# A change to a kernel

A Trainium2 kernel in raw Bass. Each change is traced through the code before it is run; then its result is given, and at the end why.

## The inputs

From the reference program:

~~~python
D_MODEL = 1024
BATCH = 1
SEQ = 1024
DEPTH = 1
DEC_BATCH = 8
DEC_SEQ = 4
PAST_LEN = 8192
PAGE_SIZE = 128
SSM_D_INNER = 1536
SSM_HEAD_DIM = 64
SSM_HEADS = SSM_D_INNER // SSM_HEAD_DIM
SSM_GROUPS = 4
SSM_HEADS_PER_GROUP = SSM_HEADS // SSM_GROUPS
SSM_STATE = 128
SSM_CONV = 4
SSM_CHUNK = 128
SSM_CONV_DIM = SSM_D_INNER + 2 * SSM_GROUPS * SSM_STATE
GM_WIDTH = 512
GM_GROUPS = 4
GM_GROUP_DIM = GM_WIDTH // GM_GROUPS
GM_CHUNK = 128
IN_DIM = SSM_D_INNER + SSM_CONV_DIM + SSM_HEADS + 2 * GM_WIDTH
MEM_LEN = 256
MEM_HEADS = 4
MEM_HEAD_DIM = D_MODEL // MEM_HEADS
MOE_GROUPS = 4
MOE_EXPERTS_PER_GROUP = 4
MOE_EXPERTS = MOE_GROUPS * MOE_EXPERTS_PER_GROUP
MOE_TOP_K = 2
MOE_D_FF = 512
MOE_BLOCK = 128
NORM_EPS = 1e-6
kernel_name = 'hybrid_ssd_gmlp_hmoe_decode_step'
~~~

The reference program's inputs, by name, type and shape:

~~~text
x_prompt: float32 [1, 1024, 1024]
x_sample: float32 [8, 4, 1024]
mem_prompt: float32 [1, 256, 1024]
state_ssm: float32 [1, 8, 24, 64, 128]
state_conv: float32 [1, 8, 3, 2560]
cache_mem_k: float32 [1, 8, 256, 4, 256]
cache_mem_v: float32 [1, 8, 256, 4, 256]
norm_mix: float32 [1, 1024]
w_in: float32 [1, 1024, 5144]
conv_w: float32 [1, 4, 2560]
conv_b: float32 [1, 2560]
dt_bias: float32 [1, 24]
a_log: float32 [1, 24]
d_skip: float32 [1, 24]
ssm_norm: float32 [1, 1536]
w_a_proj: float32 [1, 1536, 1024]
gm_ln_g: float32 [1, 512]
gm_ln_b: float32 [1, 512]
gm_ws: float32 [1, 4, 128, 128]
gm_bs: float32 [1, 4, 128]
w_b_proj: float32 [1, 512, 1024]
w_gate: float32 [1, 1024, 2048]
b_gate: float32 [1, 2048]
w_out: float32 [1, 1024, 1024]
norm_mem: float32 [1, 1024]
norm_memkv: float32 [1, 1024]
w_mem_q: float32 [1, 1024, 1024]
w_mem_k: float32 [1, 1024, 1024]
w_mem_v: float32 [1, 1024, 1024]
w_mem_o: float32 [1, 1024, 1024]
norm_ffn: float32 [1, 1024]
w_router_group: float32 [1, 1024, 4]
b_router_group: float32 [1, 4]
w_router_expert: float32 [1, 1024, 16]
b_router_expert: float32 [1, 4, 4]
w_expert_gate: float32 [1, 16, 1024, 512]
w_expert_up: float32 [1, 16, 1024, 512]
w_expert_down: float32 [1, 16, 512, 1024]
norm_final: float32 [1024]
~~~

## The kernel

This version passes the check below. Parts that the changes do not touch are left out, as marked.

~~~python
from contextlib import ExitStack
import numpy as np
import concourse.bass as bass
import concourse.mybir as mybir
from concourse.alu_op_type import AluOpType as ALU
ACT = mybir.ActivationFunctionType
AX = mybir.AxisListType.X
F32 = mybir.dt.float32
I32 = mybir.dt.int32
U32 = mybir.dt.uint32
F32R = mybir.dt.float32r
P = 128
BANK = 512
D = 1024
SEQ = 1024
NB, LS = 8, 4
NS = NB * LS
T = SEQ + NS
NC = SEQ // P
NT = NC + 1
# ... lines 21 to 34 left out
NE = NG * EPG
FF = 512
FK = FF // P
EPS = 1e-6
# ... lines 39 to 47 left out
    def __init__(self, eng, sem, base=0):
        self.eng, self.sem, self.base, self.n = eng, sem, base, 0
# ... lines 50 to 60 left out
        self.ctx = ExitStack()
        self.names, self.sems, self.n_out = [], [], 0
    def sb(self, name, shape, dt=F32, ctx=None):
        if name in self.names:
            name = f"{name}_{len(self.names)}"
        self.names.append(name)
        return (ctx or self.ctx).enter_context(self.nc.sbuf_tensor(name, list(shape), dt))
# ... lines 68 to 70 left out
    def alias(self, name, shape, at):
        return self.nc.alloc_sbuf_tensor_at(name, list(shape), F32R, offset=at)
    def alias32(self, name, shape, at):
        return self.nc.alloc_sbuf_tensor_at(name, list(shape), F32, offset=at)
# ... lines 75 to 77 left out
    def sem(self, name):
        s = self.nc.alloc_semaphore(name)
        self.sems.append(s)
        return s
    def keep_busy(self, bank, n):
        for _ in range(n):
            self.nc.tensor.matmul(self.psum[:, bank, 0:P], self.ident[:], self.ident[:], start=True, stop=True)
# ... lines 85 to 97 left out
    ps = g.psum
# ... lines 99 to 128 left out
def stage_norm(g, tag, x, gain, dst, tiles, x_dram=None):
    nc, ps = g.nc, g.psum
# ... lines 131 to 135 left out
        ss = g.sb("n_ss", [P, tiles], ctx=ctx)
        ms = g.sb("n_ms", [P, tiles], ctx=ctx)
        rstd = g.sb("n_rstd", [P, tiles], ctx=ctx)
        s_x = g.sem(tag + "_x_loaded")
        s_zero = g.sem(tag + "_x_padded")
        s_sq = g.sem(tag + "_squares")
        s_ms = g.sem(tag + "_means")
# ... lines 143 to 198 left out
    nc.tensor.matmul(out, ah, w_h, start=start, stop=False)
    nc.tensor.matmul(out, ah, w_l, start=False, stop=False)
    return nc.tensor.matmul(out, al, w_h, start=False, stop=stop)
# ... lines 202 to 204 left out
        self.s_w = [g.sem(f"t_w_loaded{i}") for i in range(2)]
        self.w_in = g.d["w_in"][0].rearrange("(k p) n -> p k n", p=P)
    def load(self, sp, q, col):
        sp.dma_start(self.w[:, q], self.w_in[:, :, col]).then_inc(self.s_w[q], 16)
# ... lines 209 to 215 left out
        self.s_x = [g.sem(f"r_x_loaded{i}") for i in range(self.RING)]
# ... lines 217 to 230 left out
        for name, at in VEC.items():
# ... lines 232 to 237 left out
        for dst, name in ((g.dtb[:], "dt_bias"), (g.dskip[:], "d_skip"), (g.lng[:], "gm_ln_g"),
                          (g.lnb[:], "gm_ln_b"), (g.bs[:].rearrange("p g t -> p (g t)"), "gm_bs")):
# ... lines 240 to 242 left out
        src = d["x_prompt"][0][t * P:(t + 1) * P, :] if t < NC else d["x_sample"].rearrange("b t n -> (b t) n")
        sp.dma_start(self.x[0:src.shape[0], q, :], src).then_inc(self.s_x[q], 16)
    def load(self, sp):
        self.load_x(sp, 0)
        sp.dma_start(self.gain, self.g.flat["norm_mix"].partition_broadcast(P)).then_inc(self.s_gain, 16)
        for p in range(DK // 2):
            sp.dma_start(self.w[:, 0, 2 * p:2 * p + 2, :], self.w_in[:, 2 * p:2 * p + 2, COL_V:COL_V + BANK]
                         ).then_inc(self.s_w0[p], 16)
        for t in range(1, self.RING):
            self.load_x(sp, t)
def stage_rows(g, first):
    nc, ps = g.nc, g.psum
# ... lines 255 to 259 left out
    with ExitStack() as ctx:
        wh = g.sb("r_w_high", [P, DK, BANK], F32R, ctx=ctx)
        wl = g.sb("r_w_low", [P, DK, BANK], F32R, ctx=ctx)
# ... lines 263 to 266 left out
        junk = zs[:, 0:2, :].rearrange("p b n -> p (b n)")
# ... lines 268 to 275 left out
        ah, al = g.acs_parts
        s_at, s_ahr, s_alr, s_ast = (g.sem("r_acs_" + n) for n in ("turned", "high", "low", "stored"))
        s_sq, s_ms, s_xr, s_xn, s_tr, s_xz = (g.sem("r_x_" + n) for n in (
            "squared", "mean", "rstd", "normed", "turned", "padded"))
        s_w = [g.sem(f"r_w_loaded{i}") for i in range(2)]
# ... lines 281 to 295 left out
        s_hh, s_hl = g.sem("r_act_high"), g.sem("r_act_low")
        s_wh, s_wl, s_wf = g.sem("r_w_high_ready"), g.sem("r_w_low_ready"), g.sem("r_w_parts_used")
        s_dh, s_dl = g.sem("r_wdt_high_ready"), g.sem("r_wdt_low_ready")
        s_vt, s_stt, s_ve, s_aexp = g.sem("r_vec_turned"), g.sem("r_state_turned"), g.sem("r_vec_read"), g.sem("r_alog_exp")
        s_hr, s_vs = g.sem("r_sample_raw"), g.sem("r_sample_v_stored")
        PW, VB = 4, 5
# ... lines 302 to 475 left out
            def square(t):
                act.wait_ge(first.s_x[t % RING], 16 * (t // RING + 1))
                if t:
                    act.wait_ge(s_sq, t)
                nc.scalar.activation(junk, x[:, t % RING, :], ACT.Square, accum_out=xs[:, t:t + 1]).then_inc(s_sq, 1)
# ... lines 481 to 546 left out
            def normed(t):
                dve.wait_ge(s_xr, t + 1)
                nc.vector.scalar_tensor_tensor(x[:, t % RING, :], x[:, t % RING, :], xs[:, t:t + 1], gr,
                                               ALU.mult, ALU.mult).then_inc(s_xn, 1)
# ... lines 551 to 654 left out
    nc, ps = g.nc, g.psum
# ... lines 656 to 658 left out
        w, s_w = first.w, first.s_w
        wh = g.sb("t_w_high", [P, 2, DK, P], F32R, ctx=ctx)
        wl = g.sb("t_w_low", [P, 2, DK, P], F32R, ctx=ctx)
# ... lines 662 to 670 left out
        s_wh, s_wl = g.sem("t_w_high_ready"), g.sem("t_w_low_ready")
# ... lines 672 to 898 left out
def stage_ssd(g):
    nc, ps = g.nc, g.psum
    hh, hl = g.hT_high, g.hT_low
    w_gate = g.d["w_gate"][0].rearrange("(k p) n -> p k n", p=P)
    XW = R * HD
# ... lines 904 to 922 left out
        y = g.sb("s_y", [P, 2, XW], ctx=ctx)
# ... lines 924 to 926 left out
        junk = g.sb("s_junk", [P, XW], ctx=ctx)
        h = g.sb("s_h", [P, G, XW], ctx=ctx)
        ss = g.sb("s_ss", [P, G], ctx=ctx)
        rs = g.sb("s_rs", [P, G], ctx=ctx)
        wh = g.sb("s_w_high", [P, 2, DK, P], F32R, ctx=ctx)
        wl = g.sb("s_w_low", [P, 2, DK, P], F32R, ctx=ctx)
# ... lines 933 to 935 left out
        s_dl = [g.sem(f"s_sums_loaded{i}") for i in range(2)]
# ... lines 937 to 939 left out
        s_xr, s_e, s_ss, s_yn, s_ye = (g.sem("s_" + x) for x in (
            "x_rows", "exp", "squares", "y_normed", "yT_written"))
        s_mn, s_cbm, s_att, s_y1, s_y2, s_h = (g.sem("s_" + x) for x in (
            "differences_clamped", "cb_masked", "att", "y1", "y2", "h_updated"))
        s_xdd, s_hd, s_y3, s_yz, s_ms, s_rs = (g.sem("s_" + x) for x in (
            "xdd", "h_decayed", "y3", "yz", "mean", "rstd"))
        s_ht, s_ho = g.sem("s_h_turned"), g.sem("s_h_rows_ready")
        s_w = [g.sem(f"s_w_loaded{i}") for i in range(2)]
        s_wh, s_wl = g.sem("s_w_high_ready"), g.sem("s_w_low_ready")
# ... lines 949 to 970 left out
            def load(c, gg):
                x = g.x_scr[c].rearrange("p f t -> p f t")
                sp.dma_start(xin[:, gg, 0:3, :], x[:, 3 * gg:3 * gg + 3, :]).then_inc(s_in[gg], 16)
                sp.dma_start(xin[:, gg, 3:5, :], x[:, XF + gg:CF:G, :]).then_inc(s_in[gg], 16)
# ... lines 975 to 1264 left out
def stage_ssd_sample(g, merge):
    nc, ps, c = g.nc, g.psum, NC
    XW = R * HD
    gain = VEC["ssm_norm"]
    RING, OUTS, PT = 5, 3, 3
    h_in = g.d["state_ssm"][0].rearrange("b (h e) p n -> h (e p) b n", e=P // HD)
    h_out = g.out["ssm_s"].rearrange("b (f p) n -> f p b n", p=P)
    XR, BR, XG, CB, AC, TA, YO, YD = 0, 3, 4, 5, 6, 7, 4, 7
# ... lines 1273 to 1296 left out
        junk = g.sb("q_junk", [P, XW], ctx=ctx)
        ss = g.sb("q_ss", [P, 1], ctx=ctx)
# ... lines 1299 to 1312 left out
        s_y, s_sq, s_ms, s_rs, s_yn, s_yt = (g.sem("q_" + x) for x in (
            "y_chain", "squares", "mean", "rstd", "y_normed", "y_turned"))
# ... lines 1315 to 1317 left out
            def load(u):
                sp.dma_start(h0[:, u % RING], h_in[u]).then_inc(s_h0[u % RING], 16)
# ... lines 1320 to 1522 left out
class MergeIn:
    KT = XF + GMF
    KS = (slice(XF, KT), slice(0, XF))
    def __init__(self, g, at):
        self.g, self.at = g, at
        self.w = g.alias32("m_w", [P, self.KT, P], at)
        self.s_w = [g.sem(f"m_w_loaded{i}") for i in range(2)]
        self.s_yb = [g.sem(f"q_prompt_y_loaded{i}") for i in range(3)]
        self.s_ho = [g.sem(f"q_h_stored{i}") for i in range(3)]
        self.src = [g.d[n][0].rearrange("(k p) n -> p k n", p=P) for n in ("w_b_proj", "w_a_proj")]
    def load(self, sp, f, q):
        sp.dma_start(self.w[:, self.KS[q]], self.src[q][:, :, bass.ds(f * P, P)]).then_inc(self.s_w[q], 16)
def stage_merge(g, first, query_w):
    nc, ps, d = g.nc, g.psum, g.d
    yh, yl = g.y_parts
    uh, ul = g.u_parts
    KT, KS = first.KT, first.KS
# ... lines 1540 to 1542 left out
        wh = g.sb("m_w_high", [P, KT, P], F32R, ctx=ctx)
        wl = g.sb("m_w_low", [P, KT, P], F32R, ctx=ctx)
        gt = g.sb("m_gates", [P, 2, T], ctx=ctx)
        mo = g.sb("m_out", [P, 2, T], ctx=ctx)
        s_w, s_yb, s_ho = first.s_w, first.s_yb, first.s_ho
# ... lines 1548 to 1550 left out
        s_wh, s_wl = g.sem("m_w_high_ready"), g.sem("m_w_low_ready")
# ... lines 1552 to 1671 left out
def stage_out_query(g, x, x_dram, w, qT, qT_at, kv_at, mem):
    nc, ps, d = g.nc, g.psum, g.d
    wv = d["w_out"][0].rearrange("(k p) n -> p k n", p=P)
    wq = d["w_mem_q"][0].rearrange("(k p) n -> p k n", p=P)
    PW, AP_, MB, TB = 4, 3, 4, 6
    TPP = NT // AP_
    QC = P // NS
    with ExitStack() as ctx:
        wh = g.alias("v_w_high", [P, DK, BANK], qT_at + DK * BANK * 4)
        wl = g.alias("v_w_low", [P, DK, BANK], kv_at)
        act_T, al = g.R1T, g.R1_low
        ah = g.sb("v_act_high", [P, DK, T], F32R, ctx=ctx)
        xn = g.sb("v_xn", [P, 2, D], ctx=ctx)
        gr = g.sb("v_gain", [P, D], ctx=ctx)
        ss = g.sb("v_squares", [P, NT], ctx=ctx)
# ... lines 1687 to 1690 left out
        s_w = [[g.sem(f"v_w_loaded{j}_{p}") for p in range(PW)] for j in range(2)]
        s_x, s_gr = g.sem("v_x_loaded"), g.sem("v_gain_loaded")
# ... lines 1693 to 1695 left out
        s_z, s_az, s_mm, s_ad, s_ah, s_al, s_wh, s_wl, s_wf = (g.sem("v_" + n) for n in (
            "x_padded", "act_padded", "product", "added", "act_high", "act_low", "w_high", "w_low", "w_parts_used"))
        s_sq, s_ms, s_rs, s_xn, s_tr, s_hh, s_hl = (g.sem("v_" + n) for n in (
            "squared", "mean", "rstd", "normed", "turned", "h_high", "h_low"))
# ... lines 1700 to 1841 left out
            def square(c):
                act.wait_ge(s_ad, order(1, c) + 1)
                if c >= 2:
                    act.wait_ge(s_tr, c - 1)
                nc.scalar.activation(xn[:, c % 2, :], x[:, c, :], ACT.Square, accum_out=ss[:, c:c + 1]).then_inc(s_sq, 1)
            def h_high(c):
                act.wait_ge(s_tr, c + 1)
                nc.scalar.activation(ah[:, :, cols(c)], turned(c), ACT.Copy).then_inc(s_hh, 1)
# ... lines 1850 to 1904 left out
            def normed(c):
                dve.wait_ge(s_rs, c + 1)
                nc.vector.scalar_tensor_tensor(xn[:, c % 2, :], x[:, c, :], ss[:, c:c + 1], gr[:],
                                               ALU.mult, ALU.mult).then_inc(s_xn, 1)
# ... lines 1909 to 1954 left out
        self.rows = g.alias32("km_rows", [P, MT, D], rows_at)
# ... lines 1956 to 1958 left out
        self.s_gr, self.s_w = g.sem("k_gain_loaded"), g.sem("k_first_w_loaded")
        self.s_sq, self.s_ms, self.s_rs, self.s_xn = (g.sem("k_" + x) for x in ("squared", "mean", "rstd", "normed"))
    def load(self, sp):
        d = self.g.d
        for t in range(MT):
            sp.dma_start(self.rows[:, t, :], d["mem_prompt"][0][t * P:(t + 1) * P, :]).then_inc(self.s_mem[t], 16)
        sp.dma_start(self.gain, self.g.flat["norm_memkv"].partition_broadcast(P)).then_inc(self.s_gr, 16)
        wk = d["w_mem_k"][0].rearrange("(k p) n -> p k n", p=P)
        for p in range(self.EARLY):
            sp.dma_start(self.w[:, p], wk[:, 2 * p:2 * p + 2, 0:BANK]).then_inc(self.s_w, 16)
def stage_memory(g, kT, vr, first):
    nc, ps, d = g.nc, g.psum, g.d
    wkv = [d[n][0].rearrange("(k p) n -> p k n", p=P) for n in ("w_mem_k", "w_mem_v")]
    KT, PB, RING, PW = 0, 4, 4, 4
# ... lines 1973 to 2019 left out
            def product(n):
                j, t = n // MT, n % MT
                pe.wait_ge(s_ml, min(n + 1, MT))
                if n >= 4:
                    pe.wait_ge(s_ev, n - 3)
                for k in range(DK):
                    if t == 0 and k % 2 == 0:
                        pe.wait_ge(s_wl, PW * j + k // 2 + 1)
                    mm = matmul3(nc, ps[:, PB + n % 4, :], mh[:, k, t * P:(t + 1) * P], ml_[:, k, t * P:(t + 1) * P],
                                 wh[:, j % 2, k, :], wl[:, j % 2, k, :], k == 0, k == DK - 1)
                mm.then_inc(s_mm, 1)
# ... lines 2031 to 2094 left out
def stage_attention(g, qT, kT, vr, oT, mem_o):
# ... lines 2096 to 2100 left out
    with ExitStack() as ctx:
# ... lines 2102 to 2125 left out
            def load(ring, src, n, sem):
                sp.dma_start(ring[:, n % 2], src[n].rearrange("(t p) n -> p t n", p=P)).then_inc(sem[n % 2], 16)
# ... lines 2128 to 2235 left out
        def _(act):
            def exp(m):
                for i in range(2):
# ... lines 2239 to 2241 left out
                    nc.scalar.activation(pr[:, m % 2, i, :], ps[:, S + m % 2, i * ML:(i + 1) * ML], ACT.Exp,
                                         bias=nb[:, m % 2, i:i + 1], scale=SCALE,
                                         accum_out=sm[:, m % 2, i:i + 1]).then_inc(s_e, 1)
# ... lines 2245 to 2254 left out
            def sample_exp(n):
                act.wait_ge(t_nb, n + 1)
                nc.scalar.activation(prs[:], ps[:, SS, 0:ML], ACT.Exp, bias=st[:, 1:2], scale=SCALE,
                                     accum_out=st[:, 2:3]).then_inc(t_e, 1)
# ... lines 2259 to 2270 left out
        def _(dve):
# ... lines 2272 to 2277 left out
            def normed(m):
                q = m % 2
                dve.wait_ge(s_e, 2 * m + 2)
                nc.vector.reciprocal(ri[:, q, :], sm[:, q, :]).then_inc(s_ri, 1)
                dve.wait_ge(s_ri, m + 1)
                nc.vector.tensor_tensor(pr[:, q], pr[:, q], last(ri[:, q, :], ML), ALU.mult).then_inc(s_pn, 1)
# ... lines 2284 to 2332 left out
def stage_o_router(g, act_T, w, x, m):
    nc, ps, d = g.nc, g.psum, g.d
    NR = NG + NE
    PW, MB, TQ, LG, PR, CN, TB = 4, 4, 4, 6, 7, 0, 1
# ... lines 2337 to 2341 left out
    with ExitStack() as ctx:
        wh = g.sb("o_w_high", [P, DK, BANK], F32R, ctx=ctx)
        wl = g.sb("o_w_low", [P, DK, BANK], F32R, ctx=ctx)
        ah = g.sb("o_act_high", [P, DK, TP], F32R, ctx=ctx)
        al = g.R1_low
# ... lines 2347 to 2349 left out
        ss = g.sb("o_ss", [P, NT], ctx=ctx)
# ... lines 2351 to 2375 left out
        dst = g.sb("o_dest", [P, 2, NT], ctx=ctx)
# ... lines 2377 to 2392 left out
        s_gr, s_w, s_xst = g.sem("o_gain_loaded"), g.sem("o_w_loaded"), [g.sem(f"o_xg_stored{i}") for i in range(2)]
        s_res = [g.sem(f"o_residual_stored{i}") for i in range(NT)]
        s_mm, s_ad, s_ah, s_al, s_wh, s_wl, s_wf = (g.sem("o_" + n) for n in (
            "product", "added", "act_high", "act_low", "w_high", "w_low", "w_parts_used"))
        s_sq, s_ms, s_rstd, s_xg = g.sem("o_squares"), g.sem("o_means"), g.sem("o_rstd_ready"), g.sem("o_xg_ready")
        s_tr, s_ha, s_hd, s_lt = g.sem("o_turned"), g.sem("o_hT_even"), g.sem("o_hT_odd"), g.sem("o_tile_logits")
        s_c, s_c2, s_v, s_x, s_p, s_pr, s_tb, s_oh = (g.sem("o_" + n) for n in (
# ... lines 2400 to 2456 left out
        def _(pe):
# ... lines 2458 to 2465 left out
            def product(j, c):
# ... lines 2467 to 2540 left out
        def _(act):
# ... lines 2542 to 2549 left out
            def square(t):
                act.wait_ge(s_ad, NT + t + 1)
                if t >= 2:
                    act.wait_ge(s_tr, t - 1)
                    act.wait_ge(s_xst[t % 2], 16 * (t // 2))
                nc.scalar.activation(xg[:, t % 2, :], x[:, t, :], ACT.Square, accum_out=ss[:, t:t + 1]).then_inc(s_sq, 1)
# ... lines 2556 to 2578 left out
        def _(dve):
# ... lines 2580 to 2598 left out
            def normed(t):
                dve.wait_ge(s_rstd, t + 1)
                nc.vector.scalar_tensor_tensor(xg[:, t % 2, :], x[:, t, :], ss[:, t:t + 1], gr[:],
                                               ALU.mult, ALU.mult).then_inc(s_xg, 1)
# ... lines 2603 to 2728 left out
PC = DK * FF // 2
PIECES = 6
GU = 4
DW = PIECES - GU
def place_pieces(g):
# ... lines 2734 to 2736 left out
    g.pieces = g.big[:, 0:PIECES * PC].rearrange("p (q n) -> p q n", n=PC)
    g.s_piece = [g.sem(f"e_piece_loaded{i}") for i in range(PIECES)]
    def load_piece(sp, e, p):
        half, kt = p % 2, (DK, DK, FK)[p // 2] // 2
        src = weights[p // 2][e][:, half * kt:(half + 1) * kt, :]
        sp.dma_start(g.pieces[:, p, :].rearrange("p (k n) -> p k n", k=kt), src).then_inc(g.s_piece[p], 16)
    g.load_piece = load_piece
# ... lines 2744 to 2750 stand in the diff
        wl = g.sb("e_w_low", [P, PIECES, PC], F32R, ctx=ctx)
        tab = m.tab
        idx = g.sb("e_idx", [P, 1], U32, ctx=ctx)
        rows = g.sb("e_rows", [P, 1], U32, ctx=ctx)
        xb = g.sb("e_x", [P, D], ctx=ctx)
        xh = g.sb("e_xT_high", [P, DK, P], F32R, ctx=ctx)
        xl = g.sb("e_xT_low", [P, DK, P], F32R, ctx=ctx)
        sg = g.sb("e_silu", [P, FF], ctx=ctx)
        hh = g.sb("e_h", [P, FF], ctx=ctx)
        hth = g.sb("e_hT_high", [P, FK, P], F32R, ctx=ctx)
        htl = g.sb("e_hT_low", [P, FK, P], F32R, ctx=ctx)
        ob = g.sb("e_out", [P, D], ctx=ctx)
# ... lines 2763 to 2783 stand in the diff
        s_x = g.sem("e_x_gathered")
        s_wh, s_wl, s_dh, s_dl, s_xt, s_xh, s_xl, s_g, s_u, s_sg, s_h, s_ht, s_hh, s_hl, s_dn, s_oc, s_o, s_of = (
            g.sem("e_" + x) for x in (
                "w_high", "w_low", "down_high", "down_low", "x_turned", "x_high", "x_low", "gate", "up", "silu",
                "h", "h_turned", "h_high", "h_low", "down", "out_copied", "out_stored", "out_free"))
        block = ctx.enter_context(nc.Block("experts"))
        def rows_of(c):
            return P if c < NC else NS
        def start(eng, e):
            return eng.value_load(m.start[0:1, bass.ds(e, 1)], min_val=0, max_val=NBLK)
        def more(eng, e):
            return eng.value_load(m.more[0:1, bass.ds(e, 1)], min_val=0, max_val=NBLK)
# ... lines 2796 to 2813 stand in the diff
                for p in pieces:
                    if p < GU:
                        sp.wait_ge(s_wl, (e - 1) * GU + p + 1)
                    else:
                        sp.wait_ge(s_dl, (e - 1) * DW + p - GU + 1)
                    g.load_piece(sp, e, p)
            load(1, range(GU))
# ... lines 2821 to 2837 stand in the diff
                pool.wait_ge(s_xt, b + 1)
                pool.sem_inc(s_go, 1)
                nc.gpsimd.tensor_copy(idx[:], tab[:, bass.ds(b, 1)]).then_inc(s_ix, 1)
                pool.wait_ge(s_ix, b + 1)
                pool.sem_inc(s_go, 1)
                nc.gpsimd.indirect_dma_start(
                    out=xb[:], out_offset=None, in_=g.h_scr,
                    in_offset=bass.IndirectOffsetOnAxis(ap=idx[:, 0:1], axis=0)).then_inc(s_x, 16)
            def finish(b):
# ... lines 2847 to 2851 left out
                nc.gpsimd.indirect_dma_start(
                    out=g.res_scr, out_offset=bass.IndirectOffsetOnAxis(ap=rows[:, 0:1], axis=0),
                    in_=ob[:], in_offset=None, compute_op=ALU.add).then_inc(s_o, 16)
                pool.wait_ge(s_o, b * 16 + 16)
                pool.sem_inc(s_of, 1)
            for b in range(3):
# ... lines 2858 to 2915 stand in the diff
            pe.sem_inc(s_xt, 1)
            def turn(b):
                pe.wait_ge(s_x, b * 16 + 16)
                pe.wait_ge(s_xl, b)
                for k in range(DK):
# ... lines 2921 to 2933 stand in the diff
                return mm
            def hidden(e, b):
                pe.wait_ge(s_xl, b + 1)
                pe.wait_ge(s_sg, b)
                product(GA, xh, xl, 0, DK, FF, 0, lambda i: pe.wait_ge(s_wl, e * GU + 1 + i)).then_inc(s_g, 1)
                pe.wait_ge(s_h, b)
                product(UP, xh, xl, 2, DK, FF, 0, lambda i: pe.wait_ge(s_wl, e * GU + 3 + i)).then_inc(s_u, 1)
                turn(b + 1)
            def down(e, b):
                pe.wait_ge(s_hl, b + 1)
                pe.wait_ge(s_oc, b)
# ... lines 2945 to 2979 stand in the diff
                return nc.scalar.activation(dst, src, ACT.Copy)
            def turned(b):
                act.wait_ge(s_xt, b + 2)
                act.wait_ge(s_u, b)
                copy_(xh[:].rearrange("p k t -> p (k t)"), flat(ps[:, X:X + 2, :])).then_inc(s_xh, 1)
# ... lines 2985 to 2990 left out
            def silu(b):
                act.wait_ge(s_g, b + 1)
                act.wait_ge(s_h, b)
                nc.scalar.activation(sg[:], ps[:, GA, :], ACT.Silu).then_inc(s_sg, 1)
            def h_high(b):
                act.wait_ge(s_ht, b + 1)
                act.wait_ge(s_dn, b)
                copy_(hth[:].rearrange("p k t -> p (k t)"), ps[:, HT, :]).then_inc(s_hh, 1)
            def down_parts(e):
# ... lines 3000 to 3029 stand in the diff
                if not final:
                    high(e + 1, 0)
                    high(e + 1, 1)
                turned(b + 1)
# ... lines 3034 to 3048 stand in the diff
            high(0, 1)
# ... lines 3050 to 3056 stand in the diff
                dve.wait_ge(s_xh, b + 1)
                nc.vector.tensor_tensor(xl[:].rearrange("p k t -> p (k t)"), flat(ps[:, X:X + 2, :]),
                                        xh[:].bitcast(F32).rearrange("p k t -> p (k t)"), ALU.subtract).then_inc(s_xl, 1)
            def low(e, p):
                dve.wait_ge(s_wh, e * GU + p + 1)
                nc.vector.tensor_tensor(wl[:, p, :], raw[:, p, :], wh[:, p, :].bitcast(F32),
# ... lines 3063 to 3068 left out
            def h_low(b):
                dve.wait_ge(s_hh, b + 1)
                nc.vector.tensor_tensor(htl[:].rearrange("p k t -> p (k t)"), ps[:, HT, :],
                                        hth[:].bitcast(F32).rearrange("p k t -> p (k t)"), ALU.subtract).then_inc(s_hl, 1)
            def down_parts(e):
                for p in range(GU, PIECES):
# ... lines 3075 to 3086 stand in the diff
                    low(e + 1, 1)
                gated(b)
                turned(b + 1)
# ... lines 3090 to 3124 stand in the diff
        self.row = g.sb("row", [P, NBLK + 1], ctx=ctx)
        self.tw = g.sb("tw", [P, NBLK + 2], ctx=ctx)
        self.start = g.sb("start", [P, NE], I32, ctx=ctx)
        self.more = g.sb("more", [P, NE], I32, ctx=ctx)
def build(nc, d, out, stages=99):
    g = Prog(nc, d, out, stages)
    flat = {}
# ... lines 3132 to 3144 left out
    g.res_scr = nc.dram_tensor("res_scr", [T + P, D], F32, kind="Internal").ap()
# ... lines 3146 to 3275 left out
~~~

## The check

Each version is built for the chip and then run in the instruction-level simulator with its race detector on. The run must end, and the outputs must be finite and agree with the reference within bounds. A version can fail by a data race, a semaphore race, a deadlock, NaN or inf, wrong values, a read of memory that it has not written, or a refusal by the build. The simulator fills memory that was never written with NaN and refuses most reads of bytes that still belong to an earlier tile.

## Change 1, to the kernel above

~~~diff
--- before.py
+++ after.py
@@ -2744,7 +2744,7 @@
 FAR = 65536.0
 def stage_experts(g, m):
     nc, ps, d = g.nc, g.psum, g.d
-    X, GA, UP, HT, DN = 0, 2, 3, 4, 5
+    X, GA, UP, HT, DN, SPREAD = 0, 2, 3, 4, 5, 7
     with ExitStack() as ctx:
         raw, s_w = g.pieces, g.s_piece
         wh = g.sb("e_w_high", [P, PIECES, PC], F32R, ctx=ctx)
@@ -2763,21 +2763,35 @@
         far = g.sb("e_sample_rows", [P, NBLK + 1], ctx=ctx)
         row_s = g.sb("e_sample_row", [P, NBLK + 1], U32, ctx=ctx)
         free = [g.big[:, i * D:(i + 1) * D] for i in range(2 * NT)]
-        held = GU * PC // D
+        held = DW * PC // D
         kept = PIECES * PC // D
-        x = free[kept:] + free[0:NT - (2 * NT - kept)]
-        gf, rr, r1, ly = free[held - 4:held]
-        junk = g.sb("e_y_squares", [P, 2, D], ctx=ctx)
-        ss = g.sb("e_squares", [P, NT + 2], ctx=ctx)
-        rows0, idx_s, idx_s1 = (g.sb("e_" + n, [P, 1], U32, ctx=ctx) for n in ("rows_last", "idx_sample", "idx_sample_before"))
+        raw_l = g.big[:, 0:DW * PC].rearrange("p (q n) -> p q n", n=PC)
+        wl_l = g.alias("e_last_down_low", [P, DW, PC], g.big_at)
+        wh_l = g.alias("e_last_down_high", [P, DW, PC], g.big_at + kept * D * 4)
+        x = free[kept + held:] + free[held:kept]
+        x, gf = x[0:NT], x[NT]
+        order = [NC] + list(range(NC))
+        groups = (order[0:2], order[2:5], order[5:8], order[8:9])
+        rr, r1 = (g.sb("e_" + n, [P, D], ctx=ctx) for n in ("last_rows", "before_rows"))
+        ss = g.sb("e_squares", [P, NT + 3], ctx=ctx)
+        rows0, rows1, idx_s, idx_s1 = (g.sb("e_" + n, [P, 1], U32, ctx=ctx) for n in (
+            "rows_last", "rows_before", "idx_sample", "idx_sample_before"))
+        to_p, to_s = (g.sb("e_" + n, [P, 1], U32, ctx=ctx) for n in ("before_to_prompt", "before_to_sample"))
+        row_l, row_b, far_b, tw_l, tw_b, both = (g.sb("e_" + n, [P, 1], ctx=ctx) for n in (
+            "row_last", "row_before", "sample_row_before", "weight_last", "weight_before", "in_both"))
+        diag = g.sb("e_rows_diagonal", [P, P], ctx=ctx)
+        same = g.sb("e_same_row", [P, P], ctx=ctx)
         s_far, s_main, s_gf, s_rr = (g.sem("e_" + n) for n in ("sample_rows", "others_added", "gain_loaded", "last_rows_gathered"))
         s_l = [g.sem(f"e_x_loaded{i}") for i in range(NT)]
-        s_fo = g.sem("e_y_stored")
+        s_fs, s_fo = g.sem("e_y_sample_stored"), g.sem("e_y_stored")
         s_ss, s_ms, s_rs, s_y = (g.sem("e_y_" + n) for n in ("squares", "mean", "rstd", "ready"))
-        s_last, s_la, s_lx = (g.sem("e_last_" + n) for n in ("out", "added", "indices"))
-        s_r1 = g.sem("e_before_rows_gathered")
-        s_lss, s_lms, s_lrs, s_ly, s_lo = ([g.sem(f"e_{w}_{n}") for w in ("before", "last")] for n in (
-            "squares", "mean", "rstd", "ready", "stored"))
+        s_lx, s_dg, s_rt, s_sm, s_to = (g.sem("e_" + n) for n in (
+            "last_indices", "rows_diagonal", "rows_spread", "same_rows", "before_targets"))
+        s_d0, s_ob0, s_ov, s_rp, s_fin, s_fss = (g.sem("e_last_" + n) for n in (
+            "down_half", "before_half", "shared", "rows_ready", "sum", "sum_squares"))
+        s_r1, s_r1a, s_bss = g.sem("e_before_rows_gathered"), g.sem("e_before_added"), g.sem("e_before_squares")
+        s_lms, s_lrs, s_ly, s_lo = ([g.sem(f"e_{w}_{n}") for w in ("before", "last")] for n in (
+            "mean", "rstd", "ready", "stored"))
         s_ix = g.sem("e_idx_ready")
         s_rw = g.sem("e_rows_ready")
         s_go = g.sem("e_waited")
@@ -2796,18 +2810,23 @@
         def within(b):
             return nc.s_assert_within(b, 0, NBLK - 2, skip_runtime_bounds_check_because=(
                 "an expert's blocks are at most its slots over 128 and one more, NBLK - 1 in all"))
-        def each_block(eng, plain, last_of):
+        def each_block(eng, plain, last_of, at_last):
             def expert(e, final):
                 first, n = start(eng, e), more(eng, e)
                 with eng.If(n > 0):
                     with eng.Fori(0, n) as i:
-                        plain(e, i, within(first + i))
+                        plain(e, i, within(first + i), final)
                 last_of(e, n, within(first + n), final)
             with eng.Fori(0, NE - 1) as e:
                 expert(e, False)
+            at_last()
             expert(NE - 1, True)
         def flat(ap):
             return ap.rearrange("p b t -> p (b t)")
+        def spans(i):
+            cols = [c for c in groups[i] if c < NC]
+            return [(cols[0], cols[-1] + 1, P)] + [(NC, NT, NS)] * (NC in groups[i])
+        rstds = [sum(len(spans(q)) for q in range(i + 1)) for i, q in enumerate(groups) for _ in q]
         @block.sync
         def _(sp):
             def load(e, pieces):
@@ -2821,17 +2840,23 @@
             with sp.Fori(0, NE - 2) as e:
                 load(e + 2, range(GU))
                 load(e + 1, range(GU, PIECES))
-            load(NE - 1, range(GU, PIECES))
+            down_w = d["w_expert_down"][0].rearrange("e (k p) n -> e p k n", p=P)[NE - 1]
+            for i in range(DW):
+                sp.wait_ge(s_wl, (NE - 1) * GU + i + 1)
+                sp.dma_start(raw_l[:, i, :].rearrange("p (k n) -> p k n", n=D),
+                             down_w[:, i * (FK // 2):(i + 1) * (FK // 2), :]).then_inc(s_w[GU + i], 16)
             sp.wait_ge(s_wl, NE * GU)
+            sp.wait_ge(s_dl, (NE - 1) * DW)
             sp.dma_start(gf, g.flat["norm_final"].partition_broadcast(P)).then_inc(s_gf, 16)
             sp.wait_ge(s_main, 1)
-            for c in range(NT):
+            for c in order:
                 sp.dma_start(x[c][0:rows_of(c)], g.res_scr[c * P:c * P + rows_of(c), :]).then_inc(s_l[c], 16)
-            for c in range(NT):
-                sp.wait_ge(s_y, c + 1)
+            for i, c in enumerate(order):
+                sp.wait_ge(s_y, i + 1)
                 dst = g.out["y_p"][c * P:(c + 1) * P, :] if c < NC else g.out["y_s"]
-                sp.dma_start(dst, x[c][0:rows_of(c)]).then_inc(s_fo, 16)
-            sp.wait_ge(s_fo, 16 * NT)
+                sp.dma_start(dst, x[c][0:rows_of(c)]).then_inc(s_fo if c < NC else s_fs, 16)
+            sp.wait_ge(s_fs, 16)
+            sp.wait_ge(s_fo, 16 * NC)
         @block.gpsimd
         def _(pool):
             def gather(b):
@@ -2858,58 +2883,70 @@
                 gather(b)
             nb = within(start(pool, NE - 1) + more(pool, NE - 1))
             before = within(nb - 1)
+            pool.wait_ge(s_far, 3)
+            for dst, src, b in ((row_l, m.row, nb), (row_b, m.row, before), (far_b, far, before), (tw_l, m.tw, within(nb + 1)), (tw_b, m.tw, nb),
+                                (rows0, tab, nb), (rows1, tab, before), (idx_s, row_s, nb)):
+                nc.gpsimd.tensor_copy(dst[:], src[:, bass.ds(b, 1)]).then_inc(s_lx, 1)
+            pool.wait_ge(s_lx, 8)
+            nc.gpsimd.tensor_scalar(diag[:], g.ident[:], row_l[:, 0:1], None, ALU.mult).then_inc(s_dg, 1)
             with pool.Fori(0, before) as b:
                 gather(b + 3)
                 finish(b)
             pool.sem_inc(s_main, 1)
-            gather(nb + 2)
+            nc.gpsimd.indirect_dma_start(
+                out=rr[:], out_offset=None, in_=g.res_scr,
+                in_offset=bass.IndirectOffsetOnAxis(ap=rows0[:, 0:1], axis=0)).then_inc(s_rr, 16)
+            nc.gpsimd.indirect_dma_start(
+                out=r1[:], out_offset=None, in_=g.res_scr,
+                in_offset=bass.IndirectOffsetOnAxis(ap=rows1[:, 0:1], axis=0)).then_inc(s_r1, 16)
+            def factors(i):
+                for c, (lo, hi, n) in enumerate(spans(i)):
+                    s = ss[0:n, lo:hi]
+                    pool.wait_ge(s_ss, sum(len(q) for q in groups[0:i + 1]))
+                    nc.gpsimd.tensor_scalar(s, s, 1.0 / D, EPS, ALU.mult, ALU.add).then_inc(s_ms, 1)
+                for c, (lo, hi, n) in enumerate(spans(i)):
+                    s = ss[0:n, lo:hi]
+                    pool.wait_ge(s_ms, sum(len(spans(q)) for q in range(i + 1)))
+                    nc.gpsimd.tensor_tensor(s, s, g.mhalf[0:n, 0:hi - lo], ALU.pow).then_inc(s_rs, 1)
+            def factor(i):
+                s = ss[:, NT + i:NT + i + 1]
+                nc.gpsimd.tensor_scalar(s, s, 1.0 / D, EPS, ALU.mult, ALU.add).then_inc(s_lms[i], 1)
+                pool.wait_ge(s_lms[i], 1 + i)
+                nc.gpsimd.tensor_tensor(s, s, g.mhalf[:, 0:1], ALU.pow).then_inc(s_lrs[i], 1)
+            def to_prompt(i, row, src):
+                nc.gpsimd.indirect_dma_start(
+                    out=g.out["y_p"], out_offset=bass.IndirectOffsetOnAxis(ap=row[:, 0:1], axis=0),
+                    in_=src[:], in_offset=None, bounds_check=SEQ - 1, oob_is_err=False).then_inc(s_lo[i], 16)
+            def to_sample(i, row, src):
+                nc.gpsimd.indirect_dma_start(
+                    out=g.out["y_s"], out_offset=bass.IndirectOffsetOnAxis(ap=row[:, 0:1], axis=0),
+                    in_=src[:], in_offset=None, bounds_check=NS - 1, oob_is_err=False).then_inc(s_lo[i], 16)
+            factors(0)
+            pool.wait_ge(s_r1, 16)
             pool.wait_ge(s_oc, nb)
             pool.sem_inc(s_go, 1)
-            nc.gpsimd.tensor_copy(rows[:], tab[:, bass.ds(before, 1)]).then_inc(s_lx, 1)
-            nc.gpsimd.tensor_copy(rows0[:], tab[:, bass.ds(nb, 1)]).then_inc(s_lx, 1)
-            pool.wait_ge(s_far, 3)
-            nc.gpsimd.tensor_copy(idx_s1[:], row_s[:, bass.ds(before, 1)]).then_inc(s_lx, 1)
-            nc.gpsimd.tensor_copy(idx_s[:], row_s[:, bass.ds(nb, 1)]).then_inc(s_lx, 1)
-            pool.wait_ge(s_lx, 4)
-            for c in range(NT):
-                pool.wait_ge(s_l[c], 16)
-            nc.gpsimd.indirect_dma_start(
-                out=g.res_scr, out_offset=bass.IndirectOffsetOnAxis(ap=rows[:, 0:1], axis=0),
-                in_=ob[:], in_offset=None, compute_op=ALU.add).then_inc(s_o, 16)
-            def scaled(c, n, squares, mean, rstd, at):
-                pool.wait_ge(squares, at + 1)
-                nc.gpsimd.tensor_scalar(ss[0:n, c:c + 1], ss[0:n, c:c + 1], 1.0 / D, EPS, ALU.mult, ALU.add).then_inc(mean, 1)
-                pool.wait_ge(mean, at + 1)
-                nc.gpsimd.tensor_tensor(ss[0:n, c:c + 1], ss[0:n, c:c + 1], g.mhalf[0:n, 0:1], ALU.pow).then_inc(rstd, 1)
-            def written(i, row, row_in_sample, src):
-                pool.wait_ge(s_ly[i], 1)
-                nc.gpsimd.indirect_dma_start(
-                    out=g.out["y_p"], out_offset=bass.IndirectOffsetOnAxis(ap=row[:, 0:1], axis=0),
-                    in_=src, in_offset=None, bounds_check=SEQ - 1, oob_is_err=False).then_inc(s_lo[i], 16)
-                nc.gpsimd.indirect_dma_start(
-                    out=g.out["y_s"], out_offset=bass.IndirectOffsetOnAxis(ap=row_in_sample[:, 0:1], axis=0),
-                    in_=src, in_offset=None, bounds_check=NS - 1, oob_is_err=False).then_inc(s_lo[i], 16)
-                pool.wait_ge(s_lo[i], 32)
-            pool.wait_ge(s_ss, NT)
-            nc.gpsimd.tensor_scalar(ss[:, 0:NC], ss[:, 0:NC], 1.0 / D, EPS, ALU.mult, ALU.add).then_inc(s_ms, 1)
-            nc.gpsimd.tensor_scalar(ss[0:NS, NC:NT], ss[0:NS, NC:NT], 1.0 / D, EPS, ALU.mult, ALU.add).then_inc(s_ms, 1)
-            pool.wait_ge(s_ms, 2)
-            nc.gpsimd.tensor_tensor(ss[:, 0:NC], ss[:, 0:NC], g.mhalf[:, 0:NC], ALU.pow).then_inc(s_rs, 1)
-            nc.gpsimd.tensor_tensor(ss[0:NS, NC:NT], ss[0:NS, NC:NT], g.mhalf[0:NS, 0:1], ALU.pow).then_inc(s_rs, 1)
-            pool.wait_ge(s_o, nb * 16)
-            pool.sem_inc(s_of, 1)
-            nc.gpsimd.indirect_dma_start(
-                out=r1, out_offset=None, in_=g.res_scr,
-                in_offset=bass.IndirectOffsetOnAxis(ap=rows[:, 0:1], axis=0)).then_inc(s_r1, 16)
-            nc.gpsimd.indirect_dma_start(
-                out=rr, out_offset=None, in_=g.res_scr,
-                in_offset=bass.IndirectOffsetOnAxis(ap=rows0[:, 0:1], axis=0)).then_inc(s_rr, 16)
-            for i in range(2):
-                scaled(NT + i, P, s_lss[i], s_lms[i], s_lrs[i], 0)
-            pool.wait_ge(s_fo, 16 * NT)
-            written(0, rows, idx_s1, r1)
-            written(1, rows0, idx_s, ly)
-            pool.wait_ge(s_x, nb * 16 + 48)
+            nc.gpsimd.tensor_tensor(r1[:], r1[:], ob[:], ALU.add).then_inc(s_r1a, 1)
+            factors(1)
+            pool.wait_ge(s_bss, 1)
+            factor(0)
+            factors(2)
+            factors(3)
+            pool.wait_ge(s_fss, 2)
+            nc.gpsimd.tensor_tensor(ss[:, NT + 1:NT + 2], ss[:, NT + 1:NT + 2], ss[:, NT + 2:NT + 3], ALU.add).then_inc(s_lms[1], 1)
+            pool.wait_ge(s_lms[1], 1)
+            factor(1)
+            pool.wait_ge(s_to, 2)
+            pool.wait_ge(s_fs, 16)
+            pool.wait_ge(s_ly[0], 1)
+            to_sample(0, to_s, r1)
+            pool.wait_ge(s_ly[1], 1)
+            to_sample(1, idx_s, rr)
+            pool.wait_ge(s_fo, 16 * NC)
+            to_prompt(0, to_p, r1)
+            to_prompt(1, rows0, rr)
+            pool.wait_ge(s_lo[0], 32)
+            pool.wait_ge(s_lo[1], 32)
+            pool.wait_ge(s_x, nb * 16 + 32)
             pool.sem_inc(s_go, 1)
         @block.tensor
         def _(pe):
@@ -2921,13 +2958,13 @@
                     tr = nc.tensor.transpose(ps[:, X + k // 4, (k % 4) * P:(k % 4 + 1) * P],
                                              xb[:, k * P:(k + 1) * P], g.ident[:])
                 tr.then_inc(s_xt, 1)
-            def product(bank, ah, al, p, kt, n, col, split):
+            def product(bank, ah, al, p, kt, n, col, split, w=(wh, wl)):
                 for k in range(kt):
                     half = k // (kt // 2)
                     if k % (kt // 2) == 0:
                         split(half)
                     q, at = p + half, (k % (kt // 2)) * n + col
-                    w_h, w_l = wh[:, q, at:at + BANK], wl[:, q, at:at + BANK]
+                    w_h, w_l = (t[:, q, at:at + BANK] for t in w)
                     nc.tensor.matmul(ps[:, bank, :], ah[:, k, :], w_h, start=(k == 0), stop=False)
                     nc.tensor.matmul(ps[:, bank, :], ah[:, k, :], w_l, start=False, stop=False)
                     mm = nc.tensor.matmul(ps[:, bank, :], al[:, k, :], w_h, start=False, stop=(k == kt - 1))
@@ -2945,35 +2982,67 @@
                 for j in range(2):
                     mm = product(DN + j, hth, htl, 4, FK, D, j * BANK,
                                  lambda i: pe.wait_ge(s_dl, e * DW + 1 + i))
+                    if j == 0:
+                        mm.then_inc(s_d0, 1)
                 mm.then_inc(s_dn, 1)
+            def last_down_half(j):
+                mm = product(DN + j, hth, htl, 0, FK, D, j * BANK,
+                             lambda i: pe.wait_ge(s_dl, (NE - 1) * DW + 1 + i), (wh_l, wl_l))
+                mm.then_inc(s_d0 if j == 0 else s_dn, 1)
+            def last_down(b):
+                pe.wait_ge(s_hl, b + 1)
+                pe.wait_ge(s_oc, b)
+                for j in range(2):
+                    last_down_half(j)
+            def shared(b, j):
+                if j == 0:
+                    pe.wait_ge(s_xl, b + 2)
+                    pe.wait_ge(s_ob0, 1)
+                else:
+                    pe.wait_ge(s_oc, b)
+                nc.tensor.matmul(ps[:, X + j, :], same[:], ob[:, j * BANK:(j + 1) * BANK], start=True, stop=True).then_inc(s_ov, 1)
             def turn_h(b):
                 pe.wait_ge(s_h, b + 1)
                 pe.wait_ge(s_hl, b)
                 for k in range(FK):
                     tr = nc.tensor.transpose(ps[:, HT, k * P:(k + 1) * P], hh[:, k * P:(k + 1) * P], g.ident[:])
                 tr.then_inc(s_ht, 1)
-            def others(e, first):
+            def others(e, first, down_of):
                 n = more(pe, e)
                 with pe.If(n > 0):
                     with pe.Fori(0, n) as i:
                         b = within(first + i)
                         hidden(e, b + 1)
-                        down(e, b)
+                        down_of(b)
                         turn_h(b + 1)
             g.keep_busy(UP, 23)
             turn(0)
             g.keep_busy(UP, 6)
             hidden(0, 0)
+            pe.wait_ge(s_dg, 1)
+            nc.tensor.matmul(ps[:, SPREAD, 0:P], g.ones[:], diag[:], start=True, stop=True).then_inc(s_rt, 1)
             turn_h(0)
-            others(0, 0)
-            with pe.Fori(0, NE - 1) as e:
+            others(0, 0, lambda b: down(0, b))
+            with pe.Fori(0, NE - 2) as e:
                 b = within(start(pe, e) + more(pe, e))
                 hidden(e + 1, b + 1)
                 down(e, b)
                 turn_h(b + 1)
-                others(e + 1, b + 1)
-            g.keep_busy(UP, 28)
-            down(NE - 1, within(start(pe, NE - 1) + more(pe, NE - 1)))
+                others(e + 1, b + 1, lambda b: down(e + 1, b))
+            b = within(start(pe, NE - 2) + more(pe, NE - 2))
+            hidden(NE - 1, b + 1)
+            down(NE - 2, b)
+            turn_h(b + 1)
+            others(NE - 1, b + 1, last_down)
+            nb = within(start(pe, NE - 1) + more(pe, NE - 1))
+            pe.wait_ge(s_sm, 1)
+            shared(nb, 0)
+            g.keep_busy(SPREAD, 6)
+            pe.wait_ge(s_hl, nb + 1)
+            pe.wait_ge(s_oc, nb)
+            last_down_half(0)
+            shared(nb, 1)
+            last_down_half(1)
         @block.scalar
         def _(act):
             def copy_(dst, src):
@@ -3000,30 +3069,47 @@
                 act.wait_ge(s_dn, start(act, e))
                 high_down(e, 4)
                 high_down(e, 5)
-            def out(n, done):
+            def out(n):
                 act.wait_ge(s_dn, n)
                 act.wait_ge(s_of, n)
                 nc.scalar.activation(ob[:], flat(ps[:, DN:DN + 2, :]), ACT.Copy,
-                                     scale=m.tw[:, bass.ds(n, 1)]).then_inc(done, 1)
-            def square(c):
+                                     scale=m.tw[:, bass.ds(n, 1)]).then_inc(s_oc, 1)
+            def out_half(n, j, halves, done):
+                act.wait_ge(halves, n)
+                act.wait_ge(s_of, n)
+                act.wait_ge(s_lx, 8)
+                nc.scalar.activation(ob[:, j * BANK:(j + 1) * BANK], ps[:, DN + j, :], ACT.Copy,
+                                     scale=tw_b[:, 0:1]).then_inc(done, 1)
+            junk = (flat(ps[:, GA:GA + 2, :]), xb[:])
+            def square(i, b):
+                c = order[i]
                 n = rows_of(c)
                 act.wait_ge(s_l[c], 16)
-                if c >= 2:
-                    act.wait_ge(s_ss, c - 1)
-                nc.scalar.activation(junk[0:n, c % 2, :], x[c][0:n], ACT.Square, accum_out=ss[0:n, c:c + 1]).then_inc(s_ss, 1)
+                if i == 0:
+                    act.wait_ge(s_h, b + 1)
+                if i >= 2:
+                    act.wait_ge(s_ss, i - 1)
+                nc.scalar.activation(junk[i % 2][0:n], x[c][0:n], ACT.Square, accum_out=ss[0:n, c:c + 1]).then_inc(s_ss, 1)
             def last_squares():
-                act.wait_ge(s_r1, 16)
+                act.wait_ge(s_r1a, 1)
                 act.wait_ge(s_ss, NT)
-                nc.scalar.activation(junk[:, 0, :], r1, ACT.Square, accum_out=ss[:, NT:NT + 1]).then_inc(s_lss[0], 1)
-                act.wait_ge(s_la, 1)
-                nc.scalar.activation(junk[:, 1, :], ob[:], ACT.Square, accum_out=ss[:, NT + 1:NT + 2]).then_inc(s_lss[1], 1)
-            def plain(e, i, b):
+                nc.scalar.activation(junk[1], r1[:], ACT.Square, accum_out=ss[:, NT:NT + 1]).then_inc(s_bss, 1)
+                for j in range(2):
+                    act.wait_ge(s_fin, j + 1)
+                    nc.scalar.activation(junk[0][:, j * BANK:(j + 1) * BANK], rr[:, j * BANK:(j + 1) * BANK], ACT.Square,
+                                         accum_out=ss[:, NT + 1 + j:NT + 2 + j]).then_inc(s_fss, 1)
+            def last_high():
+                for i in range(DW):
+                    act.wait_ge(s_w[GU + i], NE * 16)
+                    copy_(wh_l[:, i, :], raw_l[:, i, :]).then_inc(s_dh, 1)
+            def plain(e, i, b, final):
                 silu(b)
                 turned(b + 1)
                 with act.If(b > 0):
-                    out(b, s_oc)
-                with act.If(i < 1):
-                    down_parts(e)
+                    out(b)
+                if not final:
+                    with act.If(i < 1):
+                        down_parts(e)
                 h_high(b)
             def last_of(e, n, b, final):
                 silu(b)
@@ -3034,15 +3120,20 @@
                 if not final:
                     high(e + 1, 2)
                     high(e + 1, 3)
-                with act.If(b > 0):
-                    out(b, s_oc)
-                with act.If(n < 1):
-                    down_parts(e)
-                h_high(b)
-                if final:
-                    for c in range(NT):
-                        square(c)
-                    out(b + 1, s_last)
+                if not final:
+                    with act.If(b > 0):
+                        out(b)
+                    with act.If(n < 1):
+                        down_parts(e)
+                    h_high(b)
+                else:
+                    for i in range(2):
+                        square(i, b)
+                    out_half(b, 0, s_d0, s_ob0)
+                    out_half(b, 1, s_dn, s_oc)
+                    h_high(b)
+                    for i in range(2, NT):
+                        square(i, b)
                     last_squares()
             act.sem_inc(s_of, 1)
             high(0, 0)
@@ -3050,7 +3141,7 @@
             turned(0)
             high(0, 2)
             high(0, 3)
-            each_block(act, plain, last_of)
+            each_block(act, plain, last_of, last_high)
         @block.vector
         def _(dve):
             def turned(b):
@@ -3075,12 +3166,18 @@
                     dve.wait_ge(s_dh, e * DW + p - GU + 1)
                     nc.vector.tensor_tensor(wl[:, p, :], raw[:, p, :], wh[:, p, :].bitcast(F32),
                                             ALU.subtract).then_inc(s_dl, 1)
-            def plain(e, i, b):
+            def plain(e, i, b, final):
                 gated(b)
                 turned(b + 1)
-                with dve.If(i < 1):
-                    down_parts(e)
+                if not final:
+                    with dve.If(i < 1):
+                        down_parts(e)
                 h_low(b)
+            def last_low():
+                for i in range(DW):
+                    dve.wait_ge(s_dh, (NE - 1) * DW + i + 1)
+                    nc.vector.tensor_tensor(wl_l[:, i, :], raw_l[:, i, :], wh_l[:, i, :].bitcast(F32),
+                                            ALU.subtract).then_inc(s_dl, 1)
             def last_of(e, n, b, final):
                 if not final:
                     low(e + 1, 0)
@@ -3090,35 +3187,68 @@
                 if not final:
                     low(e + 1, 2)
                     low(e + 1, 3)
-                with dve.If(n < 1):
-                    down_parts(e)
+                if not final:
+                    with dve.If(n < 1):
+                        down_parts(e)
                 h_low(b)
+            def same_rows():
+                dve.wait_ge(s_rt, 1)
+                nc.vector.tensor_scalar(same[:], ps[:, SPREAD, 0:P], row_b[:, 0:1], None, ALU.is_equal).then_inc(s_sm, 1)
+                dve.wait_ge(s_sm, 1)
+                nc.vector.tensor_reduce(both[:], same[:], AX, ALU.add).then_inc(s_sm, 1)
+                dve.wait_ge(s_sm, 2)
+                nc.vector.scalar_tensor_tensor(to_p[:], both[:], FAR, row_b[:], ALU.mult, ALU.add).then_inc(s_to, 1)
+                nc.vector.scalar_tensor_tensor(to_s[:], both[:], FAR, far_b[:], ALU.mult, ALU.add).then_inc(s_to, 1)
+            def at_last():
+                last_low()
+                same_rows()
             nc.vector.tensor_scalar(far[:], m.row[:], float(SEQ), FAR, ALU.is_lt, ALU.mult).then_inc(s_far, 1)
             dve.wait_ge(s_far, 1)
-            nc.vector.tensor_tensor(far[:], far[:], m.row[:], ALU.add).then_inc(s_far, 1)
+            nc.vector.scalar_tensor_tensor(far[:], m.row[:], -float(SEQ), far[:], ALU.add, ALU.add).then_inc(s_far, 1)
             dve.wait_ge(s_far, 2)
-            nc.vector.tensor_scalar(row_s[:], far[:], -float(SEQ), None, ALU.add).then_inc(s_far, 1)
+            nc.vector.tensor_copy(row_s[:], far[:]).then_inc(s_far, 1)
             low(0, 0)
             low(0, 1)
             turned(0)
             low(0, 2)
             low(0, 3)
-            each_block(dve, plain, last_of)
-            def normed(c):
+            each_block(dve, plain, last_of, at_last)
+            def normed(i):
+                c = order[i]
                 n = rows_of(c)
-                dve.wait_ge(s_rs, 1 if c < NC else 2)
+                dve.wait_ge(s_rs, rstds[i])
                 nc.vector.scalar_tensor_tensor(x[c][0:n], x[c][0:n], ss[0:n, c:c + 1], gf[0:n],
                                                ALU.mult, ALU.mult).then_inc(s_y, 1)
+            def rows_ready(j):
+                h = slice(j * BANK, (j + 1) * BANK)
+                if j == 0:
+                    dve.wait_ge(s_rr, 16)
+                dve.wait_ge(s_ov, j + 1)
+                nc.vector.tensor_tensor(rr[:, h], rr[:, h], ps[:, X + j, :], ALU.add).then_inc(s_rp, 1)
+            def summed(j, n):
+                h = slice(j * BANK, (j + 1) * BANK)
+                if j == 0:
+                    dve.wait_ge(s_d0, n)
+                else:
+                    dve.wait_ge(s_dn, n)
+                dve.wait_ge(s_rp, j + 1)
+                nc.vector.scalar_tensor_tensor(rr[:, h], ps[:, DN + j, :], tw_l[:, 0:1], rr[:, h],
+                                               ALU.mult, ALU.add).then_inc(s_fin, 1)
+            blocks = start(dve, NE - 1) + more(dve, NE - 1) + 1
             dve.wait_ge(s_gf, 16)
-            for c in range(NT):
-                normed(c)
-            dve.wait_ge(s_last, 1)
-            dve.wait_ge(s_rr, 16)
-            nc.vector.tensor_tensor(ob[:], ob[:], rr, ALU.add).then_inc(s_la, 1)
-            dve.wait_ge(s_lrs[0], 1)
-            nc.vector.scalar_tensor_tensor(r1, r1, ss[:, NT:NT + 1], gf, ALU.mult, ALU.mult).then_inc(s_ly[0], 1)
-            dve.wait_ge(s_lrs[1], 1)
-            nc.vector.scalar_tensor_tensor(ly, ob[:], ss[:, NT + 1:NT + 2], gf, ALU.mult, ALU.mult).then_inc(s_ly[1], 1)
+            for i in range(2):
+                normed(i)
+            rows_ready(0)
+            normed(2)
+            rows_ready(1)
+            summed(0, blocks)
+            normed(3)
+            summed(1, blocks)
+            for i in range(4, NT):
+                normed(i)
+            for i, t in enumerate((r1, rr)):
+                dve.wait_ge(s_lrs[i], 1)
+                nc.vector.scalar_tensor_tensor(t[:], t[:], ss[:, NT + i:NT + i + 1], gf, ALU.mult, ALU.mult).then_inc(s_ly[i], 1)
 class Tables:
     def __init__(self, g, ctx):
         self.tab = g.sb("tab", [P, NBLK + 1], U32, ctx=ctx)
~~~

### Trace

1. The hunks, in order.
- Header: `SPREAD` = bank 7.
- Allocation: `held` = 4, new `raw_l`, `wl_l`, `wh_l`, a new `x`/`gf` layout, `order`, `groups`, `rr`, `r1`, `diag`, `same`, target indices, new semaphores.
- `each_block` gains `at_last`; `spans` and `rstds` are new.
- SP: the last expert's down weights go into `raw_l`; stores follow `order` and split over `s_fs` and `s_fo`.
- Pool: copies (`s_lx`), `diag`, early gathers of `rr` and `r1`, factors, four scatters.
- PE: `s_d0`, `last_down_half`, `shared`, the row spread, the peeled last expert.
- ACT: `out_half`, junk in PSUM and `xb`, `last_high`.
- DVE: `last_low`, `same_rows`, `rows_ready`, `summed`, and `far` recomputed.

2. Layout of `big`. PC = 8*512/2 = 2048, so a piece is two slots of D. Pieces 0 to 5 are slots 0 to 11. `raw_l` and `wl_l` are slots 0 to 3; `wh_l` starts at `kept` = 12 and takes 12 to 15. `x = free[16:] + free[4:12]` has ten entries: nine tiles in 16, 17, 4 to 10, and `gf` in 11. Nothing overlaps except `wl_l` on `raw_l`, an elementwise subtraction in place. Slots 4 to 11 are reloaded after `s_wl >= NE*GU` and `s_dl >= (NE-1)*DW`, which cover every reader of pieces 2 to 5.

3. Does the DMA into `raw_l[:, i]` overtake a reader of piece i? It waits for `(NE - 1) * GU + i + 1` on `s_wl`, the last expert's low part, and that part itself follows `s_wh`. Both readers are finished.

4. Does that DMA share a semaphore with one still awaited? It increments `s_w[GU + i]`, the semaphore of the ordinary down loads. The old path used `sp.wait_ge(s_dl, (e - 1) * DW + p - GU + 1)`, so expert 14's down parts had been consumed before expert 15's load was issued. The new path waits only for `s_wl` at 61 and 62, that is, `low(15, 0)` and `low(15, 1)`.

5. When does DVE reach those? In `last_of(14)` it runs `low(e + 1, 0)`, `low(e + 1, 1)`, `gated`, `turned`, `low` 2 and 3, and only then `with dve.If(n < 1): down_parts(e)`. If `more[14]` is at least 1, `down_parts(14)` ran in `plain` at i = 0, before `low(15, 0)`, and the order holds through `s_dh`. If it is 0, both lows can complete before either engine has consumed expert 14's down pieces. ACT also puts `down_parts(14)` after `high(15, 3)`. That wait line is left out; `act.wait_ge(s_w[GU + i], NE * 16)` for expert 15 makes 15*16 = 240 the corresponding count for expert 14.

6. Following n = 0: SP issued expert 14's down load after `s_dl` reached 27 and 28, then waits only for `s_wl` 61. No printed line between observes that load landing. Two DMAs can be in flight on `s_w[4]`, from 224 towards 240 and 256. The Trainium skill's DMA page warns of this case: a wait on a semaphore shared by two DMAs in flight can pass on the later one's early engine completions, because each engine posts its own increment. ACT could then split a half-landed piece 4. Whether expert 14 has n = 0 depends on the routing: 1056 tokens times two choices over sixteen experts is 132 rows each on average, so a one-block expert is quite likely.

7. Block counts, with nb the last block. Gathers run from 0 to `before + 2` = nb+1, so nb+2 of them, and the final wait is `nb * 16 + 32`. `s_of` is 1 + `before` = nb, matching `out_half`. `s_d0` gives nb at block nb-1 and nb+1 at the end; DVE waits for `blocks` = nb+1. `s_oc` reaches nb with `out_half(b, 1, ...)`.

8. PSUM. ACT's junk is banks 2 and 3; `act.wait_ge(s_h, b + 1)` puts it after `silu` and `gated` have read them, and PE no longer writes UP there. `shared` overwrites bank 0 after `s_xl >= b + 2`, which follows both readers of `turn(nb+1)`. Half 1 of DN is overwritten after `s_oc >= nb`. Bank 7 is rewritten by `keep_busy(SPREAD, 6)` only after `s_sm` 1. DVE reads DN+0 while PE writes X+1 or DN+1: different banks. Junk in `xb` follows `turned(b + 1)`, after the last gather's transpose.

9. Could the early wait on `s_dg` stop PE? Pool first performs gather(2), needing `s_xt` 3: the seed, turn(0) and turn(1), all before that wait. `s_far` comes from DVE's first lines. At the end, PE waits for `s_ob0`, ACT for `s_l`, SP for `s_main`, and Pool's `finish(nb-2)` for earlier output. `normed(0)` needs `s_rs` 2 from `factors(0)`, whose two squares precede `out_half`. The chain has no cycle.

10. Values. `diag` times ones spreads `row_l[m]` over partitions, so `same[k, m]` marks equal rows, and as `lhsT` it adds the matching rows of `ob` to `rr`. `rr` and `r1` are gathered without the last two blocks; `r1` receives `ob`. Rows in both blocks get FAR added in `to_p` and `to_s`, past `bounds_check`. `tw_l` reads column nb+1 and `tw_b` nb, matching `out(n)`. `far` equals the former value minus SEQ, as `row_s` needs.

11. The scatters into `y_p`, and those into `y_s`, no longer wait for one another. Real rows differ because of FAR, and unconverted padding rows are out of bounds, so the bytes are disjoint; a check over whole tensors would object, which the Trainium skill does not say. The plain stores precede through `s_fs` and `s_fo`. `ss` column NT+1: `s_lms[1]` reaches 1, then 2, as `factor(1)` waits.

12. Weighing: bank reuse, counts and arithmetic close. The riskiest place is the last down load on `s_w[GU + i]`, issued on `s_wl` alone while expert 14's load on the same semaphore may still be awaited. It breaks when that expert has one block and is ordered otherwise, so the failure is not certain. The forecast is a semaphore race there, close against a pass.

Verdict before the run: it fails with a semaphore race (chance of passing: 48 in 100).

### Result

The version failed with a semaphore race.

~~~text
SemaphoreRace: Activation (I-13384) waits for semaphore $105 e_piece_loaded4 >= 240, which can be met by SP (I-12119) (incremented it to 240) and also by SP (I-12131) (incremented it to 256): on hardware the wait may pass after either.
~~~

## Trying a fix

Steps 4 to 6 found this fault. The increments to 240 and 256 on e_piece_loaded4 are the loads for experts 14 and 15. SP must first see expert 14's `s_dl`: 29 for piece 4, and 30 for piece 5, which has the same slip. Step 6's 27 and 28 belong to expert 13.

~~~diff
--- before.py
+++ after.py
@@ -2844,4 +2844,5 @@
             for i in range(DW):
                 sp.wait_ge(s_wl, (NE - 1) * GU + i + 1)
+                sp.wait_ge(s_dl, (NE - 2) * DW + i + 1)
                 sp.dma_start(raw_l[:, i, :].rearrange("p (k n) -> p k n", n=D),
                              down_w[:, i * (FK // 2):(i + 1) * (FK // 2), :]).then_inc(s_w[GU + i], 16)
~~~

DVE raises `s_dl` to 29 and 30 only after `s_dh`, which ACT raises after its waits for 240. Each increment to 256 is then ordered after the wait that it disturbed. Expert 14's down loads are already issued, and its split needs nothing from the new loads, so no cycle arises. No count or space changes. The remaining risk is a hidden second fault, chiefly the unordered scatters into `y_p` and `y_s`. Chance of passing: 72 in 100.

The patched version passed the check.

The pass confirms that `s_dl` at 29 and 30 orders both loads; it was not run on a chip. The patch cures the fault. With n = 0 it gives up issuing these loads before expert 14's down parts are split; with n at least 1 that order held already. That ACT raises `s_dh` after its wait for 240 rests on left-out lines. The scatters that the forecast feared passed unchanged.

## Why change 1 failed

Before the change, `load(NE - 1, range(GU, PIECES))` protected these lines: it waited until expert 14's down parts had been consumed. The new loop kept the semaphores and dropped that wait.

An increment that a wait did not count is safe when ordered after the wait, or after the increments that it counted. Here it was neither. The Trainium skill's DMA page gives the chip's side: a later load's engine increments can fill the earlier count, so a half-landed piece could be split (not run).

The trace in hindsight. Steps 4 to 6 decided it and hold: the shared semaphore, 61 and 62 on `s_wl` against the old wait on `s_dl`, and the n = 0 branch. Step 5 inferred the awaited 240 because its line is left out; the message confirms that value. Step 6's view that expert 14 quite likely has n = 0 was a guess from an average of 132 rows; the result fits it, but n is not printed. Step 11's doubt about unordered scatters into one output is settled for this check: the patched version keeps them. On a chip that is not run.

To carry over. When a DMA is moved to an earlier point but keeps its old semaphore, check on every branch, including a zero-trip one, that the new DMA is issued only after the previous load's wait on that semaphore has finished, or after that load's own increments have all arrived.
